# A change to a kernel

A Trainium2 kernel in Tile. Each change is traced through the code before it is run; then its result is given, and at the end why.

## The inputs

From the reference program:

~~~python
D_MODEL = 1024
BATCH = 1
SEQ = 1024
DEPTH = 1
N_MEM = 256
D_MIX = D_MODEL
ML_HEADS = 4
ML_DH = D_MIX // 2 // ML_HEADS
ML_W = ML_HEADS * ML_DH
ML_CHUNK = 64
CONV_W = 4
FX_HEADS = 8
FX_DH = (D_MIX - ML_W) // FX_HEADS
FX_W = FX_HEADS * FX_DH
Q_BLOCK = 128
X_HEADS = 4
X_DH = D_MODEL // X_HEADS
D_FF = 4 * D_MODEL
EPS = 1e-6
IN_SIZES = (2 * ML_W, ML_W, ML_W, ML_HEADS, ML_HEADS, FX_W, FX_W, FX_W, FX_HEADS)
IN_COLS = 4 * ML_W + 2 * ML_HEADS + 3 * FX_W + FX_HEADS
kernel_name = "hymba_mlstm_fox_hybrid"
_drawn_inputs = setup_inputs
def setup_inputs(seed: int = 0) -> dict:
    key = jax.random.key(seed)
    ks = jax.random.split(key, 24)
    f32 = jnp.float32
    def w(k, shape, fan_in):
        return jax.random.normal(k, shape, f32) * (fan_in ** -0.5)
    def gain(k, shape):
        return 1.0 + 0.1 * jax.random.normal(k, shape, f32)
    def small(k, shape):
        return 0.01 * jax.random.normal(k, shape, f32)
    return {
        "x": jax.random.normal(ks[0], (BATCH, SEQ, D_MODEL), f32),
        "mem": jax.random.normal(ks[1], (BATCH, N_MEM, D_MODEL), f32),
        "ln1": gain(ks[2], (DEPTH, D_MODEL)),
        "w_in": w(ks[3], (DEPTH, D_MODEL, IN_COLS), D_MODEL),
        "ml_conv_w": w(ks[4], (DEPTH, CONV_W, 2 * ML_W), CONV_W),
        "ml_conv_b": small(ks[5], (DEPTH, 2 * ML_W)),
        "ml_b_i": small(ks[6], (DEPTH, ML_HEADS)),
        "ml_b_f": 3.0 + 0.1 * jax.random.normal(ks[7], (DEPTH, ML_HEADS), f32),
        "ml_norm": gain(ks[8], (DEPTH, ML_W)),
        "fx_b_f": 3.0 + 0.1 * jax.random.normal(ks[9], (DEPTH, FX_HEADS), f32),
        "w_out": w(ks[10], (DEPTH, D_MIX, D_MODEL), D_MIX),
        "ln_x": gain(ks[11], (DEPTH, D_MODEL)),
        "ln_mem": gain(ks[12], (DEPTH, D_MODEL)),
        "w_xq": w(ks[13], (DEPTH, D_MODEL, D_MODEL), D_MODEL),
        "w_xkv": w(ks[14], (DEPTH, D_MODEL, 2 * D_MODEL), D_MODEL),
        "w_xo": w(ks[15], (DEPTH, D_MODEL, D_MODEL), D_MODEL),
        "ln2": gain(ks[16], (DEPTH, D_MODEL)),
        "w_ff1": w(ks[17], (DEPTH, D_MODEL, D_FF), D_MODEL),
        "w_ff2": w(ks[18], (DEPTH, D_FF, D_MODEL), D_FF),
        "ln_f": gain(ks[19], (D_MODEL,)),
    }
def setup_inputs(seed=0):
    import zlib
    import numpy as np
    out = dict(_drawn_inputs(seed))
    spreads = {}
    factors = {'ml_conv_b': 8.0,
     'ml_b_i': 64.0,
     'ml_b_f': 30.192,
     'fx_b_f': 31.696,
     'ln_x': 5.23,
     'ln_mem': 3.704}
    for name, (base, spread) in spreads.items():
        noise = np.random.default_rng([zlib.crc32(name.encode()), seed]).standard_normal(out[name].shape)
        drawn = base * np.exp(spread * noise) if base else spread * noise
        out[name] = __import__('jax').numpy.asarray(drawn.astype(out[name].dtype))
    for name, factor in factors.items():
        out[name] = (out[name] * factor).astype(out[name].dtype)
    return out
~~~

## The kernel

This version passes the check below.

~~~python
from contextlib import ExitStack
import numpy as np
import concourse.bass as bass
import concourse.tile as tile
from concourse import mybir
from concourse._compat import with_exitstack
F32 = mybir.dt.float32
F32R = mybir.dt.float32r
AF = mybir.ActivationFunctionType
ALU = mybir.AluOpType
PSUM = bass.MemoryType.PSUM
DRAM = bass.MemoryType.DRAM
P = 128
T = 1024
TH = 512
D = 1024
KT = D // P
NM = 256
MLH = 4
FXH = 8
FXD = 64
XH = 4
DFF = 4096
KX = 1
CA, CB = {0: (2, 2), 1: (1, 2), 2: (1, 4)}[KX]
EPS = 1e-6
BIG = 1e30
def log1p_poly(degree=11):
    n = 400
    t = np.cos(np.pi * (np.arange(n) + 0.5) / n)
    x = (t + 1) / 2
    c = np.polynomial.chebyshev.Chebyshev.fit(x, np.log1p(x) / x, degree - 1, domain=[0, 1])
    return [float(v) for v in c.convert(kind=np.polynomial.Polynomial).coef[::-1]]
@with_exitstack
def hybrid_layer(ctx: ExitStack, tc: tile.TileContext, a: dict, out: bass.AP):
    nc = tc.nc
    v, s, g = nc.vector, nc.scalar, nc.gpsimd
    pool = ctx.enter_context(tc.tile_pool(name="sb", bufs=1))
    psum = ctx.enter_context(tc.tile_pool(name="ps", bufs=1, space=PSUM))
    dram = ctx.enter_context(tc.tile_pool(name="dr", bufs=1, space=DRAM))
    count = [0]
    def name(tag):
        count[0] += 1
        return f"{tag}_{count[0]}"
    def sb(tag, shape, bufs, dt=F32):
        return pool.tile(shape, dt, tag=tag, name=name(tag), bufs=bufs)
    def act(dt=F32R):
        return sb("act", [P, 8, TH], 6, dt)
    BUFS = dict(a=1, b=2, c=2, d=2, e=2, f=2, p=2, y=1)
    def w4(shape=(P, 1024), dt=F32):
        t = sb("w4", [P, 1024], 9, dt)[: shape[0]]
        return t.rearrange("p (a b) -> p a b", b=shape[2]) if len(shape) == 3 else t
    def z4():
        return sb("z4", [P, T + 3], 2)
    def w2(tag, n=512, dt=F32, p=P):
        return sb("r_" + tag, [P, 512], BUFS[tag], dt)[:p, :n]
    def col(tag, n=1, bufs=3):
        return sb("c_" + tag, [P, 8], bufs)[:, :n]
    def ps_tile(tag, bufs, width=512):
        return psum.tile([P, width], F32, tag=tag, name=name(tag), bufs=bufs)
    def sc():
        return ps_tile("sc", 2, 1024)
    def tp():
        return ps_tile("tp", 2)
    def ov_():
        return ps_tile("ov", 1)
    turn = [0]
    banks = ["tp", "mm", "tp"]
    def mm():
        tag = banks[turn[0] % len(banks)]
        turn[0] += 1
        return ps_tile(tag, 1 if tag == "mm" else 2)
    def const(n, shape, dt=F32):
        return pool.tile(shape, dt, tag=n, name=n, bufs=1)
    load = nc.sync.dma_start
    ones = const("ones", [P, 1])
    g.memset(ones, 1.0)
    ident = const("ident", [P, P])
    g.memset(ident, 1.0)
    g.affine_select(out=ident, in_=ident, pattern=[[-1, P]], compare_op=ALU.is_equal, fill=0.0, base=0, channel_multiplier=1)
    BF16 = mybir.dt.bfloat16
    identb = const("identb", [P, P], BF16)
    v.tensor_copy(identb, ident)
    causal = const("causal", [P, P], BF16)
    g.memset(causal, 0.0)
    g.affine_select(out=causal, in_=causal, pattern=[[-1, P]], compare_op=ALU.is_ge, fill=-BIG, base=0, channel_multiplier=1)
    half = const("half", [P, 8])
    g.memset(half, -0.5)
    vec = const("vec", [P, a["vec"].shape[1]])
    def split(hi, lo, src, scale=None):
        if scale is None:
            s.activation(hi, src, AF.Copy)
            v.tensor_tensor(out=lo, in0=src, in1=hi.bitcast(F32), op=ALU.subtract)
        else:
            s.activation(hi, src, AF.Copy, scale=scale)
            v.scalar_tensor_tensor(out=lo, in0=src, scalar=scale, in1=hi.bitcast(F32), op0=ALU.mult, op1=ALU.subtract)
    aid = [v]
    spare = {}
    def rotate(*tags):
        spare[tags] = spare.get(tags, -1) + 1
        return w2(tags[spare[tags] % len(tags)])
    def weights(src, n=1024):
        return weight_parts(weight_load(src, n))
    def weight_load(src, n=1024):
        raw = sb("wr", [P, 1024], 2)[:, :n]
        load(raw, src)
        return raw
    def weight_parts(raw):
        n = raw.shape[1]
        hi = sb("wh", [P, 1024], 3, F32R)[:, :n]
        lo = sb("wl", [P, 1024], 3, F32R)[:, :n]
        parts = 2 if aid[0] is g else 1
        for i in range(parts):
            c = slice(i * n // parts, (i + 1) * n // parts)
            s.activation(hi[:, c], raw[:, c], AF.Copy)
        for i in range(parts):
            c = slice(i * n // parts, (i + 1) * n // parts)
            aid[0].tensor_tensor(out=lo[:, c], in0=raw[:, c], in1=hi[:, c].bitcast(F32), op=ALU.subtract)
        return hi, lo
    def mm3(ps, w, x, first, last):
        nc.tensor.matmul(ps, w[1], x[0], start=first, stop=False)
        nc.tensor.matmul(ps, w[0], x[1], start=False, stop=False)
        nc.tensor.matmul(ps, w[0], x[0], start=False, stop=last)
    def both(pair, f):
        return f(pair[0]), f(pair[1])
    def rsqrt_cols(out_, sums, scale, n):
        var = col("var", n)
        v.tensor_scalar(out=var, in0=sums, scalar1=scale, scalar2=EPS, op0=ALU.mult, op1=ALU.add)
        y = col("y", n)
        g.tensor_tensor(out=y, in0=var, in1=half[:, :n], op=ALU.pow)
        t = col("t", n)
        v.tensor_tensor(out=t, in0=y, in1=y, op=ALU.mult)
        v.tensor_tensor(out=t, in0=t, in1=var, op=ALU.mult)
        v.tensor_scalar(out=t, in0=t, scalar1=-0.5, scalar2=1.5, op0=ALU.mult, op1=ALU.add)
        v.tensor_tensor(out=out_, in0=y, in1=t, op=ALU.mult)
    def spread(ps, cols, n):
        for t in range(n):
            nc.tensor.matmul(ps[:, t * P : (t + 1) * P], cols[:, t : t + 1].broadcast_to([P, P]), ident, start=True, stop=True)
    def sum_cols(ps, src, n):
        for t in range(n):
            nc.tensor.matmul(ps[:, t : t + 1], src[:, t * P : (t + 1) * P], ones, start=True, stop=True)
    def square_sum(acc, x, first, by=s, add=v):
        sq = acc if first else w2("c")[:, : x.shape[-1]]
        if by is s:
            s.activation(sq, x, AF.Square)
        else:
            by.tensor_tensor(out=sq, in0=x, in1=x, op=ALU.mult)
        if not first:
            add.tensor_tensor(out=acc, in0=sq, in1=acc, op=ALU.add)
    def rsqrt_row(acc, r, nt, parts=1):
        ps = ov_()
        for t in range(nt):
            for e in range(parts):
                at = (e * nt + t) * P
                nc.tensor.matmul(ps[:, t : t + 1], acc[:, at : at + P], ones, start=e == 0, stop=e == parts - 1)
        rsqrt_cols(r, ps[:, :nt], 1.0 / D, nt)
        rb = ov_()
        spread(rb, r, nt)
        return rb[:, : nt * P]
    def norm_spread(x):
        acc = w2("b")
        for k in range(KT):
            square_sum(acc, x[:, k], k == 0)
        return rsqrt_row(acc, col("r", 4), 4)
    def norm_split(x, gain, hi, lo):
        rb = norm_spread(x)
        for k in range(KT):
            h = w2("f")
            v.scalar_tensor_tensor(out=h, in0=x[:, k], scalar=vec[:, gain + k : gain + k + 1], in1=rb, op0=ALU.mult, op1=ALU.mult)
            split(hi[:, k], lo[:, k], h)
    row = const("row", [P, T])
    rcol = const("rcol", [P, 8])
    def proj(w, x, tiles, kn=KT, order=None, into=None):
        wv = both(w, lambda t: t.rearrange("p (k c) -> p k c", k=kn))
        for half, n in order or [(hf, n) for n in range(tiles) for hf in range(2)]:
            ps = mm() if into is None else into
            for k in range(kn):
                mm3(ps, both(wv, lambda t: t[:, k, n * P : (n + 1) * P]), both(x[half], lambda t: t[:, k]), k == 0, k == kn - 1)
            yield n, half, ps
    VEC = {}
    at = 0
    for n_, w_ in (("ln1", 8), ("ln_x", 8), ("ln_mem", 8), ("ln2", 8), ("ln_f", 8), ("conv_w", 32), ("conv_b", 8), ("ml_norm", 4), ("b_i", 1), ("b_f", 1)):
        VEC[n_] = at
        at += w_
    load(vec, a["vec"])
    kxd = dram.tile([XH, P, 2, 2, NM], F32, name="kxd")
    vxd = dram.tile([XH, P, 2, 2, NM], F32, name="vxd")
    hmd = dram.tile([P, 2, KT, NM], F32, name="hmd")
    row_m = const("row_m", [P, NM])
    rcol_m = const("rcol_m", [P, 2])
    def mem_prepare():
        acc = w2("b")
        for i in range(KT // 2):
            raw = w2("f")
            load(raw.rearrange("p (k c) -> p k c", k=2), a["mem"][:, 2 * i : 2 * i + 2])
            square_sum(acc, raw, i == 0)
            hi = w2("p", dt=F32R)
            for e in range(2):
                c = slice(e * NM, e * NM + NM)
                gain = vec[:, VEC["ln_mem"] + 2 * i + e :][:, 0:1]
                split(hi[:, c], raw[:, c].bitcast(F32R), raw[:, c], gain)
            for p_, t in enumerate((hi.bitcast(F32), raw)):
                load(hmd[:, p_, 2 * i : 2 * i + 2], t.rearrange("p (k c) -> p k c", k=2))
        s.activation(row_m, rsqrt_row(acc, rcol_m, 2, 2), AF.Copy)
    def mem_keys(hm, n):
        w = both(weights(a["w_xk"][n]), lambda t: t.rearrange("p (k c) -> p k c", k=KT))
        ps = mm()
        for k in range(KT):
            mm3(ps[:, :NM], both(w, lambda t: t[:, k]), (hm[:, 0, k], hm[:, 1, k]), k == 0, k == KT - 1)
        lo = w2("p", NM)
        with tc.high_priority():
            v.tensor_tensor(out=lo, in0=ps[:, :NM], in1=row_m, op=ALU.mult)
        hi = w2("p", NM, F32R)
        split(hi, lo.bitcast(F32R), lo)
        load(kxd[n // 2, :, 0, n % 2], hi.bitcast(F32))
        load(kxd[n // 2, :, 1, n % 2], lo)
    def mem_values(hm, hd):
        ws = [both(weights(a["w_xv"][hd, i]), lambda t: t.rearrange("p (k c) -> p k c", k=4)) for i in range(2)]
        for t in range(2):
            ps = mm()[:, :NM]
            for k in range(KT):
                x = (hm[:, 0, k, t * P : (t + 1) * P], hm[:, 1, k, t * P : (t + 1) * P])
                mm3(ps, x, both(ws[k // 4], lambda z: z[:, k % 4]), k == 0, k == KT - 1)
            o = w2("p", dt=F32R).rearrange("p (e c) -> p e c", e=2)
            with tc.high_priority():
                split(o[:, 0], o[:, 1], ps, rcol_m[:, t : t + 1])
            load(vxd[hd, :, :, t], o.bitcast(F32))
    xa = act(F32)
    xb = [w4((P, 2, TH)) for _ in range(4)]
    xs = [[xa[:, k] for k in range(KT)], [xb[k // 2][:, k % 2] for k in range(KT)]]
    h = [(act(), act()), (act(), act())]
    mv = (act(), act())
    def mv_sink(t, c, ps):
        split(mv[0][:, t, c * 256 : c * 256 + 256], mv[1][:, t, c * 256 : c * 256 + 256], ps, rcol[:, t : t + 1])
    def load_x(hf, i):
        for k in range(4 * i, 4 * i + 4):
            load(xs[hf][k], a["x"][:, k, hf * TH : hf * TH + TH])
    raws = []
    for i in range(2):
        raws.append(weight_load(a["w_mv"][0, i]))
        load_x(0, i)
    for i in range(2):
        load_x(1, i)
    wg_raw = z4()[:, : KT * 16].rearrange("p (k c) -> p k c", k=KT)
    load(wg_raw, a["w_gate"])
    accs = []
    ws = []
    tiles = []
    def cut_x(hf, i, by):
        for k in range(4 * i, 4 * i + 4):
            split(h[hf][0][:, k], h[hf][1][:, k], xs[hf][k], vec[:, VEC["ln1"] + k :][:, 0:1])
            if by is not None:
                square_sum(accs[hf], xs[hf][k], k == 0, by)
    def first_values(hf, i):
        for t in range(4):
            for k in range(4 * i, 4 * i + 4):
                x = both(h[hf], lambda z: z[:, k, t * P : (t + 1) * P])
                mm3(tiles[hf][t], x, both(ws[i], lambda z: z[:, k % 4]), k == 0, k == KT - 1)
    def factors(hf):
        s.activation(row[:, hf * TH : hf * TH + TH], rsqrt_row(accs[hf], rcol[:, 4 * hf : 4 * hf + 4], 4), AF.Copy)
    for hf in range(2):
        wide = sc()
        tiles.append([wide[:, 0:256], wide[:, 512:768], mm()[:, 0:256], mm()[:, 0:256]])
        accs.append(w2("b"))
    for i in range(2):
        cut_x(0, i, g)
        ws.append(both(weight_parts(raws[i]), lambda t: t.rearrange("p (k c) -> p k c", k=4)))
        first_values(0, i)
    factors(0)
    for i in range(2):
        cut_x(1, i, None)
    for t in range(4):
        mv_sink(t, 0, tiles[0][t])
    for i in range(2):
        first_values(1, i)
    for k in range(KT):
        square_sum(accs[1], xs[1][k], k == 0)
    factors(1)
    for t in range(4, 8):
        mv_sink(t, 0, tiles[1][t - 4])
    GW = 12
    wg = w4((P, KT, P), F32R)
    g.memset(wg.bitcast(F32), 0.0)
    for src, dst in ((slice(0, 4), 0), (slice(4, 16), 64)):
        n_ = src.stop - src.start
        split(wg[:, :, dst : dst + n_], wg[:, :, dst + 32 : dst + 32 + n_], wg_raw[:, :, src])
    lf = w4((GW, T))
    ii = w4((GW, T))
    for hf in range(2):
        ps = mm()
        for k in range(KT):
            for p_ in (1, 0):
                nc.tensor.matmul(ps, wg[:, k], h[hf][p_][:, k], start=k == 0 and p_ == 1, stop=k == KT - 1 and p_ == 0)
        sl = slice(hf * TH, hf * TH + TH)
        for dst, q, b in ((ii, 0, "b_i"), (lf, 64, "b_f")):
            t = w2("c", p=GW)
            s.activation(t, ps[q + 32 : q + 32 + GW], AF.Copy)
            v.tensor_tensor(out=t, in0=ps[q : q + GW], in1=t, op=ALU.add)
            v.tensor_tensor(out=t, in0=t, in1=row[:GW, sl], op=ALU.mult)
            v.tensor_scalar(out=dst[:, sl], in0=t, scalar1=vec[0:GW, VEC[b] : VEC[b] + 1], scalar2=None, op0=ALU.add)
    e = w4((GW, T))
    s.activation(e, lf, AF.Abs)
    s.activation(e, e, AF.Exp, scale=-1.0)
    poly = log1p_poly()
    q = w4((GW, T))
    v.tensor_scalar(out=q, in0=e, scalar1=poly[0], scalar2=poly[1], op0=ALU.mult, op1=ALU.add)
    v.tensor_tensor(out=q, in0=q, in1=e, op=ALU.mult)
    for c in poly[2:]:
        v.scalar_tensor_tensor(out=q, in0=q, scalar=c, in1=e, op0=ALU.add, op1=ALU.mult)
    v.scalar_tensor_tensor(out=lf, in0=lf, scalar=0.0, in1=q, op0=ALU.min, op1=ALU.subtract)
    on = w4((GW, T))
    g.memset(on, 1.0)
    cum = e
    v.tensor_tensor_scan(out=cum, data0=on, data1=lf, initial=0.0, op0=ALU.mult, op1=ALU.add)
    rel = q
    v.tensor_tensor(out=rel, in0=ii, in1=cum, op=ALU.subtract)
    run = ii
    v.tensor_tensor_scan(out=run[0:MLH], data0=rel[0:MLH], data1=rel[0:MLH], initial=0.0, op0=ALU.max, op1=ALU.max)
    top = lf
    v.tensor_tensor(out=top[0:MLH], in0=cum[0:MLH], in1=run[0:MLH], op=ALU.add)
    neg = on
    v.tensor_scalar(out=neg[0:MLH], in0=run[0:MLH], scalar1=-1.0, scalar2=None, op0=ALU.mult)
    rows = dram.tile([MLH, T], F32, name="rows")
    load(rows, neg[0:MLH])
    gcol = const("gcol", [P, 8, MLH])
    emc = const("emc", [P, 8, MLH])
    for dst, src in ((gcol, rel), (emc, top)):
        tps = ov_()
        for j in range(8):
            nc.tensor.transpose(tps[:, j * MLH : (j + 1) * MLH], src[0:MLH, j * P : (j + 1) * P], ident[:MLH, :MLH])
        s.activation(dst.rearrange("p a b -> p (a b)"), tps[:, : 8 * MLH], AF.Copy if dst is gcol else AF.Exp, scale=1.0 if dst is gcol else -1.0)
    decay = dram.tile([2, 2, GW, T], F32, name="decay")
    cut = (w4(dt=F32R)[:GW], w4(dt=F32R)[:GW])
    for sign in range(2):
        split(cut[0], cut[1], cum, 1.0 - 2.0 * sign)
        for p_ in range(2):
            load(decay[sign, p_], cut[p_].bitcast(F32))
    def token_major(w_src, sink, cs=(0, 1)):
        for c in cs:
            ws = [both(weights(w_src[c, i]), lambda t: t.rearrange("p (k c) -> p k c", k=4)) for i in range(2)]
            for t in range(8):
                hf, tt = divmod(t, 4)
                ps = mm()[:, 0:256]
                for k in range(KT):
                    x = both(h[hf], lambda z: z[:, k, tt * P : (tt + 1) * P])
                    mm3(ps, x, both(ws[k // 4], lambda z: z[:, k % 4]), k == 0, k == KT - 1)
                sink(t, c, ps)
    def conv_silu(n, hi, lo):
        w = weights(a["w_in"][n])
        z = z4()
        g.memset(z[:, 0:3], 0.0)
        for _, hf, ps in proj(w, h, 1):
            v.tensor_tensor(out=z[:, 3 + hf * TH : 3 + hf * TH + TH], in0=ps, in1=row[:, hf * TH : hf * TH + TH], op=ALU.mult)
        y = z4()[:, :T]
        cw = VEC["conv_w"] + 4 * n
        v.tensor_scalar(out=y, in0=z[:, 0:T], scalar1=vec[:, cw : cw + 1], scalar2=vec[:, VEC["conv_b"] + n : VEC["conv_b"] + n + 1], op0=ALU.mult, op1=ALU.add)
        for j in range(1, 4):
            v.scalar_tensor_tensor(out=y, in0=z[:, j : j + T], scalar=vec[:, cw + j : cw + j + 1], in1=y, op0=ALU.mult, op1=ALU.add)
        t = z[:, 0:T]
        s.activation(t, y, AF.Tanh, scale=0.5)
        v.scalar_tensor_tensor(out=y, in0=t, scalar=1.0, in1=y, op0=ALU.add, op1=ALU.mult)
        split(hi, lo, y, 0.5)
    mix = dram.tile([2, 2, P, KT, TH], F32, name="mix")
    def ml_head(hd, q, k, og):
        fac = col("fac", 8)
        nums = []
        dens = col("dens", 8)
        sqs = col("sqs", 8)
        for hf in range(2):
            nmb = w2("a")
            load(nmb, rows[hd : hd + 1, hf * TH : hf * TH + TH].broadcast_to([P, TH]))
            num = ov_()
            acc = w2("b")
            last = 4 * hf + 3
            for j in range(last + 1):
                d0 = max(0, j - 4 * hf)
                c0 = min(d0 * P, 256)
                if j % 2 == 0:
                    spp = sc()
                sp = spp[:, j % 2 * 512 : j % 2 * 512 + 512]
                ks = both(k, lambda z: z[:, j * P : (j + 1) * P])
                mm3(sp[:, c0:], ks, both(q, lambda z: z[:, hf * TH + c0 : hf * TH + TH]), True, True)
                wt = acc if j == 0 else w2("c")
                s.activation(wt[:, c0:], nmb[:, c0:], AF.Exp, bias=gcol[:, j, hd : hd + 1])
                if j >= 4 * hf:
                    n_ = d0 * P + P - c0
                    g.affine_select(out=wt[:, c0 : c0 + n_], in_=wt[:, c0 : c0 + n_], pattern=[[1, n_]], compare_op=ALU.is_ge, fill=0.0, base=c0 - d0 * P, channel_multiplier=-1)
                v.scalar_tensor_tensor(out=wt[:, c0:], in0=sp[:, c0:], scalar=float(P) ** -0.5, in1=wt[:, c0:], op0=ALU.mult, op1=ALU.mult)
                wh, wl = w2("d", dt=F32R), w2("e", dt=F32R)
                split(wh[:, c0:], wl[:, c0:], wt[:, c0:])
                if j:
                    g.tensor_tensor(out=acc[:, c0:], in0=wt[:, c0:], in1=acc[:, c0:], op=ALU.add)
                mm3(num[:, c0:], both(mv, lambda z: z[:, j, hd * P : (hd + 1) * P]), (wh[:, c0:], wl[:, c0:]), j == 0, j == last)
            nsb = w2("f")
            s.activation(nsb, num, AF.Copy)
            sq = w2("c")
            s.activation(sq, num, AF.Square)
            ps = sc()
            sum_cols(ps[:, 0:4], acc, 4)
            sum_cols(ps[:, 4:8], sq, 4)
            s.activation(dens[:, 4 * hf : 4 * hf + 4], ps[:, 0:4], AF.Abs)
            v.tensor_copy(sqs[:, 4 * hf : 4 * hf + 4], ps[:, 4:8])
            nums.append(nsb)
        v.tensor_tensor(out=dens, in0=dens, in1=emc[:, :, hd], op=ALU.max)
        rd = col("rd", 8)
        v.reciprocal(rd, dens)
        v.tensor_tensor(out=sqs, in0=sqs, in1=rd, op=ALU.mult)
        v.tensor_tensor(out=sqs, in0=sqs, in1=rd, op=ALU.mult)
        rsqrt_cols(fac, sqs, 1.0 / P, 8)
        v.tensor_tensor(out=fac, in0=fac, in1=rd, op=ALU.mult)
        for hf in range(2):
            fb = sc()[:, :TH]
            spread(fb, fac[:, 4 * hf : 4 * hf + 4], 4)
            y = nums[hf]
            v.scalar_tensor_tensor(out=y, in0=y, scalar=vec[:, VEC["ml_norm"] + hd : VEC["ml_norm"] + hd + 1], in1=fb, op0=ALU.mult, op1=ALU.mult)
            v.scalar_tensor_tensor(out=y, in0=og[:, hf * TH : hf * TH + TH], scalar=1.0, in1=y, op0=ALU.add, op1=ALU.mult)
            yh, yl = w2("y", dt=F32R), y.bitcast(F32R)
            split(yh, yl, y, 0.5)
            load(mix[hf, 0, :, hd], yh.bitcast(F32))
            load(mix[hf, 1, :, hd], yl.bitcast(F32))
    fqk = dram.tile([2, 2, 4, P, T], F32, name="fqk")
    def fx_project(which, n):
        w = weights(a["w_in"][12 + 4 * which + n])
        for _, hf, ps in proj(w, h, 1):
            lo = w2("p")
            v.scalar_tensor_tensor(out=lo, in0=ps, scalar=1.0 if which else FXD ** -0.5, in1=row[:, hf * TH : hf * TH + TH], op0=ALU.mult, op1=ALU.mult)
            hi = w2("p", dt=F32R)
            split(hi, lo.bitcast(F32R), lo)
            load(fqk[which, 0, n, :, hf * TH : hf * TH + TH], hi.bitcast(F32))
            load(fqk[which, 1, n, :, hf * TH : hf * TH + TH], lo)
    fv = []
    def fv_sink(t, c, ps):
        if c == 0:
            fv.append(w4((P, FXH, P), F32R))
        o = fv[t][:, 4 * c : 4 * c + 4]
        split(o[:, :, 0:FXD], o[:, :, FXD:], ps.rearrange("p (h c) -> p h c", h=4), rcol[:, t : t + 1])
    def ml_project(hd):
        q = (w4(dt=F32R), w4(dt=F32R))
        k = (w4(dt=F32R), w4(dt=F32R))
        conv_silu(hd, *q)
        conv_silu(MLH + hd, *k)
        og = w4()
        for _, hf, ps in proj(weights(a["w_in"][8 + hd]), h, 1):
            o = og[:, hf * TH : hf * TH + TH]
            v.tensor_tensor(out=o, in0=ps, in1=row[:, hf * TH : hf * TH + TH], op=ALU.mult)
            s.activation(o, o, AF.Tanh, scale=0.5)
        return q, k, og
    token_major(a["w_mv"], mv_sink, (1,))
    mem_prepare()
    ready = ml_project(0)
    for hd in range(MLH):
        ml_head(hd, *ready)
        if hd < MLH - 1:
            ready = ml_project(hd + 1)
        fx_project(0, hd)
        fx_project(1, hd)
    token_major(a["w_fv"], fv_sink)
    stacks = []
    for _ in range(2):
        t = act().rearrange("p a b -> p (a b)").rearrange("p (i c) -> p i c", i=4)
        g.memset(t[0:FXD, 2:4].bitcast(F32), 0.0)
        g.memset(t[32:34, 2].bitcast(F32), 1.0)
        g.memset(t[0:2, 3].bitcast(F32), 1.0)
        stacks.append(t)
    def fx_load(hd):
        n, e = divmod(hd, 2)
        hs = stacks[hd % 2]
        rng = slice(e * FXD, e * FXD + FXD)
        lo_, up = slice(0, FXD), slice(FXD, P)
        for rows_, i, which, part in ((lo_, 0, 0, 0), (up, 0, 0, 1), (lo_, 1, 1, 0), (up, 1, 1, 0), (up, 2, 0, 0), (up, 3, 1, 1)):
            load(hs[rows_, i].bitcast(F32), fqk[which, part, n, rng, :])
        for at_, i, sign in ((0, 2, 0), (32, 3, 1)):
            load(hs[at_ : at_ + 2, i].bitcast(F32), decay[sign, :, MLH + hd, :])
    def fx_scores(hd, hf):
        qs, kh, qs2, kl = (stacks[hd % 2][:, i] for i in range(4))
        pt = act(F32).rearrange("p a b -> p (a b)").rearrange("p (i c) -> p i c", i=4)
        for d in range(4):
            i = 4 * hf + d
            wid = (i + 1) * P
            it = slice(i * P, (i + 1) * P)
            mx, den, rden = col("mx"), col("den"), col("rden")
            sp = sc()
            for c0 in range(0, wid, 512):
                c1 = min(c0 + 512, wid)
                c2 = max(c1, c0 + 256)
                nc.tensor.matmul(sp[:, c0:c2], qs2[:, it], kl[:, c0:c2], start=True, stop=False)
                nc.tensor.matmul(sp[:, c0:c2], qs[:, it], kh[:, c0:c2], start=False, stop=c1 < wid)
            nc.tensor.matmul(sp[:, wid - P : wid], identb, causal, start=False, stop=True)
            v.tensor_reduce(out=mx, in_=sp[:, :wid], axis=mybir.AxisListType.X, op=ALU.max, negate=True)
            s.activation(pt[:, d, :wid], sp[:, :wid], AF.Exp, bias=mx, accum_out=den)
            v.reciprocal(rden, den)
            g.tensor_scalar(out=pt[:, d, :wid], in0=pt[:, d, :wid], scalar1=rden, scalar2=1.0, op0=ALU.mult, op1=ALU.mult)
        return pt
    def fx_values(hd, hf, pt, om):
        rng = slice(hd % 2 * FXD, hd % 2 * FXD + FXD)
        last = 4 * hf + 3
        ov = ov_()
        for j in range(last + 1):
            d0 = max(0, j - 4 * hf)
            c0 = min(d0 * P, 256)
            ps = tp()
            for d in range(d0, 4):
                nc.tensor.transpose(ps[:, d * P : (d + 1) * P], pt[:, d, j * P : (j + 1) * P], ident)
            ph, pl = w2("d", dt=F32R), w2("e", dt=F32R)
            if d0 == 3:
                g.memset(ph[:, 256:384].bitcast(F32), 0.0)
                g.memset(pl[:, 256:384].bitcast(F32), 0.0)
            split(ph[:, d0 * P :], pl[:, d0 * P :], ps[:, d0 * P :])
            vt = fv[j][:, hd]
            nc.tensor.matmul(ov[:, c0:], vt, pl[:, c0:], start=j == 0, stop=False)
            nc.tensor.matmul(ov[:, c0:], vt, ph[:, c0:], start=False, stop=j == last)
        t = w2("c")
        s.activation(t[0:FXD], ov[FXD:], AF.Copy)
        v.tensor_tensor(out=om[hf][rng], in0=ov[0:FXD], in1=t[0:FXD], op=ALU.add)
    x1d = dram.tile([2, P, KT, TH], F32, name="x1d")
    def mix_load(k0, k1, hf):
        t = act().rearrange("p (e k) c -> p e k c", e=2)
        for p_ in range(2):
            load(t[:, p_, : k1 - k0].bitcast(F32), mix[hf, p_, :, k0:k1])
        return [(t[:, 0, k], t[:, 1, k]) for k in range(k1 - k0)]
    def mix_tile(k, hf):
        t = z4()[:, :T].bitcast(F32R).rearrange("p (e c) -> p e c", e=2)
        for p_ in range(2):
            load(t[:, p_].bitcast(F32), mix[hf, p_, :, k])
        return t[:, 0], t[:, 1]
    def out_proj(w_src, src, hf, sink):
        kn = len(src)
        per = w_src.shape[2] // (kn * P)
        for n in range(KT):
            if n % per == 0:
                w = both(weights(w_src[n // per], kn * per * P), lambda t: t.rearrange("p (k c) -> p k c", k=kn))
            at_ = n % per * P
            ps = mm()
            for k in range(kn):
                mm3(ps, both(w, lambda t: t[:, k, at_ : at_ + P]), src[k], k == 0, k == kn - 1)
            sink(n, hf, ps)
    def half_sink(n, hf, ps):
        t = rotate("p", "a")
        load(t, a["x"][:, n, hf * TH : hf * TH + TH])
        with tc.high_priority():
            v.tensor_tensor(out=t, in0=ps, in1=t, op=ALU.add)
        load(x1d[hf, :, n], t)
    hm = act().rearrange("p a b -> p (a b)").rearrange("p (e k c) -> p e k c", e=2, k=KT)
    load(hm.bitcast(F32), hmd)
    mix_ml = [mix_load(0, MLH, 0)]
    banks[:] = ["mm"]
    fx_load(0)
    fx_load(1)
    MIXB = (6, 0)
    groups = [(hd, hf) for hd in range(FXH) for hf in range(2)]
    pts = {groups[0]: fx_scores(*groups[0])}
    for at, (hd, hf) in enumerate(groups):
        if at + 1 < len(groups):
            pts[groups[at + 1]] = fx_scores(*groups[at + 1])
        if hf and hd + 2 < FXH:
            fx_load(hd + 2)
        if (hd, hf) == MIXB:
            mix_ml.append(mix_load(0, MLH, 1))
        if hd % 2 == 0 and hf == 0:
            om = [w2("f"), w2("f")]
        fx_values(hd, hf, pts.pop((hd, hf)), om)
        if hd % 2:
            hi, lo = w2("y", dt=F32R), om[hf].bitcast(F32R)
            split(hi, lo, om[hf])
            load(mix[hf, 0, :, MLH + hd // 2], hi.bitcast(F32))
            load(mix[hf, 1, :, MLH + hd // 2], lo.bitcast(F32))
    aid[0] = g
    for n in range(8):
        mem_keys(hm, n)
    for n in range(XH):
        mem_values(hm, n)
    for hf in range(2):
        more = [mix_tile(k, hf) for k in range(MLH, MLH + KX)]
        out_proj(a["w_out_a"], mix_ml[hf] + more, hf, half_sink)
    aid[0] = v
    banks[:] = ["mm", "tp", "tp"]
    mix_fx = [mix_load(MLH + KX, KT, hf) for hf in range(2)]
    h2 = []
    for hf in range(2):
        hi, lo = act(), act()
        acc = w2("b")
        def full_sink(n, hf, ps):
            t = rotate("p", "d", "e")
            load(t, x1d[hf, :, n])
            v.tensor_tensor(out=t, in0=ps, in1=t, op=ALU.add)
            load(x1d[hf, :, n], t)
            split(hi[:, n], lo[:, n], t, vec[:, VEC["ln_x"] + n :][:, 0:1])
            square_sum(acc, t, n == 0, add=g)
        out_proj(a["w_out_b"], mix_fx[hf], hf, full_sink)
        s.activation(row[:, hf * TH : hf * TH + TH], rsqrt_row(acc, col("r", 4), 4), AF.Copy)
        h2.append((hi, lo))
    def cross_head(hd, hf, oh, ol):
        kx, vx = w4(dt=F32R), w4(dt=F32R)
        load(kx.bitcast(F32), kxd[hd].rearrange("p e k c -> p (e k c)"))
        load(vx.bitcast(F32), vxd[hd].rearrange("p e m c -> p (e m c)"))
        kx, vx = (t.rearrange("p (e k c) -> p e k c", e=2, k=2) for t in (kx, vx))
        vx_parts = (vx[:, 0], vx[:, 1])
        q = []
        qp = sc()
        for kk in range(2):
            t = w4(dt=F32R).rearrange("p (e c) -> p e c", e=2)
            for _, _, ps in proj(weights(a["w_xq"][2 * hd + kk]), h2, 1, order=[(hf, 0)], into=qp[:, kk * TH : kk * TH + TH]):
                qf = w2("f")
                v.scalar_tensor_tensor(out=qf, in0=ps, scalar=1.0 / 16.0, in1=row[:, hf * TH : hf * TH + TH], op0=ALU.mult, op1=ALU.mult)
                split(t[:, 0], t[:, 1], qf)
            q.append((t[:, 0], t[:, 1]))
        pts = [(w2("d", dt=F32R), w2("e", dt=F32R)) for _ in range(2)]
        pr = z4()[:, :T].rearrange("p (i c) -> p i c", i=4)
        den, rden, mxc = col("den", 4), col("rden", 4), col("mx", 4)
        sp = sc().rearrange("p (i c) -> p i c", i=4)
        for i in range(4):
            for kk in range(2):
                mm3(sp[:, i], both(q[kk], lambda z: z[:, i * P : (i + 1) * P]), (kx[:, 0, kk], kx[:, 1, kk]), kk == 0, kk == 1)
        v.tensor_reduce(out=mxc, in_=sp, axis=mybir.AxisListType.X, op=ALU.max, negate=True)
        for i in range(4):
            s.activation(pr[:, i], sp[:, i], AF.Exp, bias=mxc[:, i : i + 1], accum_out=den[:, i : i + 1])
        v.reciprocal(rden, den)
        for i in range(4):
            g.tensor_scalar(out=pr[:, i], in0=pr[:, i], scalar1=rden[:, i : i + 1], scalar2=1.0, op0=ALU.mult, op1=ALU.mult)
        for m in range(2):
            ps = tp()
            for i in range(4):
                nc.tensor.transpose(ps[:, i * P : (i + 1) * P], pr[:, i, m * P : (m + 1) * P], ident)
            split(*pts[m], ps)
        for kk in range(2):
            n = 2 * hd + kk
            ov = ov_()
            for m in range(2):
                mm3(ov, both(vx_parts, lambda z: z[:, m, kk * P : (kk + 1) * P]), pts[m], m == 0, m == 1)
            split(oh[:, n], ol[:, n], ov)
    os_ = []
    for hf in range(2):
        oh, ol = act(), act()
        for hd in range(XH):
            cross_head(hd, hf, oh, ol)
        os_.append((oh, ol))
    x2, h3 = [], []
    banks[:] = ["mm", "tp", "tp"]
    for hf in range(2):
        y = act(F32)
        for n in range(KT):
            for _, _, ps in proj(weights(a["w_xo"][n]), os_, 1, order=[(hf, 0)]):
                t = rotate("p", "y", "a")
                load(t, x1d[hf, :, n])
                v.tensor_tensor(out=y[:, n], in0=ps, in1=t, op=ALU.add)
        hi, lo = act(), act()
        norm_split(y, VEC["ln2"], hi, lo)
        h3.append((hi, lo))
        x2.append(y)
    NB = 8
    def ff_up(b):
        us = [(w4(dt=F32R), w4(dt=F32R)) for _ in range(4)]
        ws = {}
        order = [(n, hf) for n in range(4) for hf in range(2)]
        if b == 0:
            order = [(n, hf) for hf in range(2) for n in range(3)] + order[6:]
        for n, hf in order:
            if n not in ws:
                ws[n] = weights(a["w_ff1"][4 * b + n])
            for _, _, ps in proj(ws[n], h3, 1, order=[(hf, 0)]):
                sl = slice(hf * TH, hf * TH + TH)
                r = w2("b")
                s.activation(r, ps, AF.Relu)
                v.tensor_tensor(out=r, in0=r, in1=r, op=ALU.mult)
                split(us[n][0][:, sl], us[n][1][:, sl], r)
        return us
    def ff_down(b, us, halves):
        order = [(n, hf) for n in range(KT) for hf in halves]
        at = None
        for n, hf in order:
            if at != n // 2:
                at = n // 2
                w = both(weights(a["w_ff2"][b, at]), lambda t: t.rearrange("p (k c) -> p k c", k=4))
            ps = mm()
            for k in range(4):
                mm3(ps, both(w, lambda t: t[:, k, (n % 2) * P : (n % 2 + 1) * P]), both(us[k], lambda t: t[:, hf * TH : hf * TH + TH]), k == 0, k == 3)
            v.tensor_tensor(out=x2[hf][:, n], in0=ps, in1=x2[hf][:, n], op=ALU.add)
    for b in range(NB - 1):
        ff_down(b, ff_up(b), (0, 1))
    us = ff_up(NB - 1)
    w = {}
    ends = []
    def finish(acc, hf, c0, wid, parts):
        rb = rsqrt_row(acc, col("r", wid // P), wid // P, parts)
        at_ = slice(hf * TH + c0, hf * TH + c0 + wid)
        s.activation(row[:, at_], rb, AF.Copy)
        for k in range(0, KT, 2):
            y = x2[hf][:, k : k + 2, c0 : c0 + wid]
            by, rb_ = (v, rb) if k < (6 if c0 else 4 if hf else 0) else (g, row[:, at_])
            by.tensor_tensor(out=y, in0=y, in1=rb_.rearrange("p (o c) -> p o c", o=1).broadcast_to([P, 2, wid]), op=ALU.mult)
            load(out[:, k : k + 2, hf * TH + c0 : hf * TH + c0 + wid], y)
    for hf, c0, c1, order in ((0, 0, TH, range(KT)), (1, 0, 256, range(KT)), (1, 256, TH, (6, 7, 4, 5, 2, 3, 0, 1))):
        wid = c1 - c0
        parts = 1 if wid == TH else 2
        acc = w2("b")
        for n in order:
            if n // 2 not in w:
                w[n // 2] = both(weights(a["w_ff2"][NB - 1, n // 2]), lambda t: t.rearrange("p (k c) -> p k c", k=4))
            ps = mm()[:, :wid]
            for k in range(4):
                mm3(ps, both(w[n // 2], lambda t: t[:, k, (n % 2) * P : (n % 2 + 1) * P]), both(us[k], lambda t: t[:, hf * TH + c0 : hf * TH + c1]), k == 0, k == 3)
            y = x2[hf][:, n, c0:c1]
            v.tensor_tensor(out=y, in0=ps, in1=y, op=ALU.add)
            if n == order[-1] and parts == 2:
                s.activation(acc[:, wid:], y, AF.Square)
            else:
                square_sum(acc[:, :wid], y, n == order[0])
            s.activation(y, y, AF.Copy, scale=vec[:, VEC["ln_f"] + n :][:, 0:1])
            if hf == 0 or c0 == 0 and n < 2:
                if n % 2:
                    del w[n // 2]
            if ends and n == order[1]:
                finish(*ends.pop())
        ends.append((acc, hf, c0, wid, parts))
    finish(*ends.pop())
def _layout(i):
    f = lambda n: np.asarray(i[n])
    fm = lambda x: np.ascontiguousarray(x.T.reshape(8, 128, -1).transpose(1, 0, 2))
    vc = lambda x: x.reshape(-1, 128).T
    w_in = f("w_in")[0]
    o = np.cumsum([0, 1024, 512, 512, 4, 4, 512, 512, 512, 8])
    part = lambda n: w_in[:, o[n] : o[n + 1]]
    stat = lambda w, c=128: np.ascontiguousarray(w.reshape(w.shape[0] // 128, 128, w.shape[1] // c, c).transpose(2, 1, 0, 3)).reshape(w.shape[1] // c, 128, -1)
    mov = lambda w: np.ascontiguousarray(w.reshape(2, 4, 128, -1, 256).transpose(3, 0, 2, 1, 4)).reshape(-1, 2, 128, 1024)
    pad = lambda x: np.pad(x, (0, 128 - x.size))[:, None]
    vec = np.concatenate(
        [vc(f(n).reshape(-1)) for n in ("ln1", "ln_x", "ln_mem", "ln2", "ln_f")]
        + [f("ml_conv_w")[0].reshape(4, 8, 128).transpose(2, 1, 0).reshape(128, 32)]
        + [vc(f("ml_conv_b")[0]), vc(f("ml_norm")[0]), pad(f("ml_b_i")[0]), pad(np.concatenate([f("ml_b_f")[0], f("fx_b_f")[0]]))],
        axis=1,
    )
    xkv = f("w_xkv")[0]
    return {
        "x": fm(f("x")[0]),
        "mem": fm(f("mem")[0]),
        "vec": np.ascontiguousarray(vec),
        "w_gate": np.ascontiguousarray(np.concatenate([part(3), part(4), part(8)], axis=1).reshape(8, 128, 16).transpose(1, 0, 2)),
        "w_in": np.concatenate([stat(part(n)) for n in (0, 2, 5, 6)]),
        "w_mv": mov(part(1)),
        "w_fv": mov(part(7)),
        "w_out_a": stat(f("w_out")[0][: 128 * (MLH + KX)], 128 * CA),
        "w_out_b": stat(f("w_out")[0][128 * (MLH + KX) :], 128 * CB),
        "w_xq": stat(f("w_xq")[0]),
        "w_xk": stat(np.ascontiguousarray(xkv[:, :1024])),
        "w_xv": mov(xkv[:, 1024:]),
        "w_xo": stat(f("w_xo")[0]),
        "w_ff1": stat(f("w_ff1")[0]),
        "w_ff2": np.stack([stat(f("w_ff2")[0][512 * b : 512 * b + 512], 256) for b in range(8)]),
    }
def kernel(**inputs):
    import concourse.bacc as _bacc
    from concourse.bass_utils import run_bass_kernel_spmd as _run
    arrays = _layout(inputs)
    nc = _bacc.Bacc("TRN2", target_bir_lowering=False, num_devices=1)
    aps = {n: nc.dram_tensor(n, x.shape, mybir.dt.from_np(x.dtype), kind="ExternalInput").ap() for n, x in arrays.items()}
    out = nc.dram_tensor("out", [P, KT, T], F32, kind="ExternalOutput").ap()
    with tile.TileContext(nc, schedule_with_timeline_sim=True) as tc:
        hybrid_layer(tc, aps, out)
    r = _run(nc, [arrays], core_ids=[0])
    y = r.results[0]["out"]
    return np.ascontiguousarray(y.transpose(2, 1, 0)).reshape(1, T, D)
~~~

## The check

Each version is built for the chip and then run in the instruction-level simulator with its race detector on. The run must end, and the outputs must be finite and agree with the reference within bounds. A version can fail by a data race, a semaphore race, a deadlock, NaN or inf, wrong values, a read of memory that it has not written, or a refusal by the build. The simulator fills memory that was never written with NaN and refuses most reads of bytes that still belong to an earlier tile. Tile gives a tile its slot at its first write; tiles of one tag take their slots in the order in which the code first writes them, while other ready work may be reordered; a deadlock over slots is found when the kernel is built.

## Change 1, to the kernel above

~~~diff
--- before.py
+++ after.py
@@ -664,19 +664,109 @@
                 v.tensor_tensor(out=r, in0=r, in1=r, op=ALU.mult)
                 split(us[n][0][:, sl], us[n][1][:, sl], r)
         return us
-    def ff_down(b, us, halves):
-        order = [(n, hf) for n in range(KT) for hf in halves]
-        at = None
+    def pair(*tags):
+        if len(tags) == 1:
+            t = w4(dt=F32R).rearrange("p (k c) -> p k c", k=2)
+            return [t[:, 0], t[:, 1]]
+        return [w2(t, dt=F32R) for t in tags]
+    def ff_up7(b):
+        l11, l21, l22, lt1, lt2, lt3, lt4, h11, h21 = (pair("w") for _ in range(9))
+        ht1, ht2, ht3, ht4, h22 = pair("d", "d"), pair("e", "e"), pair("f", "f"), pair("p", "p"), pair("a", "y")
+        def sub(out_, x, y):
+            v.tensor_tensor(out=out_, in0=x, in1=y.bitcast(F32), op=ALU.subtract)
+        left_, right_ = {}, {}
+        ws = {}
+        order = [(n, hf) for n in range(4) for hf in range(2)]
+        if b == 0:
+            order = [(n, hf) for hf in range(2) for n in range(3)] + order[6:]
         for n, hf in order:
-            if at != n // 2:
-                at = n // 2
-                w = both(weights(a["w_ff2"][b, at]), lambda t: t.rearrange("p (k c) -> p k c", k=4))
-            ps = mm()
-            for k in range(4):
-                mm3(ps, both(w, lambda t: t[:, k, (n % 2) * P : (n % 2 + 1) * P]), both(us[k], lambda t: t[:, hf * TH : hf * TH + TH]), k == 0, k == 3)
-            v.tensor_tensor(out=x2[hf][:, n], in0=ps, in1=x2[hf][:, n], op=ALU.add)
+            if n not in ws:
+                ws[n] = weights(a["w_ff1"][4 * b + n])
+            for _, _, ps in proj(ws[n], h3, 1, order=[(hf, 0)]):
+                i, k = divmod(n, 2)
+                r = w2("b" if (i, hf) == (0, 1) else "c")
+                s.activation(r, ps, AF.Relu)
+                v.tensor_tensor(out=r, in0=r, in1=r, op=ALU.mult)
+                if (i, hf) == (0, 0):
+                    left_[k] = r
+                    split(h11[k], l11[k], r)
+                elif (i, hf) == (0, 1):
+                    right_[k] = r
+                    t = w2("c")
+                    sub(t, r, left_[k])
+                    split(ht1[k], lt1[k], t)
+                elif (i, hf) == (1, 0):
+                    split(h21[k], l21[k], r)
+                else:
+                    t = w2("c")
+                    sub(t, r, ht1[k])
+                    sub(t, t, lt1[k])
+                    split(ht2[k], lt2[k], t)
+                    split(h22[k], l22[k], r)
+                    sub(right_[k], r, right_[k])
+                    split(ht3[k], lt3[k], right_[k])
+                    sub(t, t, h21[k])
+                    sub(t, t, l21[k])
+                    split(ht4[k], lt4[k], t)
+        f = lambda hi, lo: [(hi[k], lo[k]) for k in range(2)]
+        return {1: f(h11, l11), 2: f(h21, l21), 3: f(h22, l22), 4: f(ht4, lt4), 5: f(ht1, lt1), 6: f(ht2, lt2), 7: f(ht3, lt3)}
+    def left(src):
+        q = weight_load(src).rearrange("p (q c) -> p q c", q=4)
+        q21, q11, q12, q22 = (q[:, i] for i in range(4))
+        sums = sb("wr", [P, 1024], 2).rearrange("p (q c) -> p q c", q=4)
+        s1, s2, s3, s4 = (sums[:, i] for i in range(4))
+        for o, x, y, op in ((s1, q21, q22, ALU.add), (s2, s1, q11, ALU.subtract), (s3, q11, q21, ALU.subtract), (s4, q12, s2, ALU.subtract)):
+            g.tensor_tensor(out=o, in0=x, in1=y, op=op)
+        hq = sb("z4", [P, T + 3], 2, F32R)[:, :768].rearrange("p (q c) -> p q c", q=3)
+        lq = sb("wl", [P, 1024], 3, F32R)[:, :768].rearrange("p (q c) -> p q c", q=3)
+        split(hq, lq, q[:, 1:])
+        hs, ls = (sb(t, [P, 1024], 3, F32R).rearrange("p (q c) -> p q c", q=4) for t in ("wh", "wl"))
+        split(hs, ls, sums)
+        f = lambda hi, lo, i: both((hi, lo), lambda t: t[:, i].rearrange("p (k c) -> p k c", k=2))
+        return {1: f(hq, lq, 0), 2: f(hq, lq, 1), 3: f(hs, ls, 3), 4: f(hq, lq, 2), 5: f(hs, ls, 0), 6: f(hs, ls, 1), 7: f(hs, ls, 2)}
+    def ff_down7(b, rights):
+        ahead = [left(a["w_ff2q"][b, 0])]
+        for m in range(4):
+            lefts = ahead.pop()
+            if m < 3:
+                ahead.append(left(a["w_ff2q"][b, m + 1]))
+            pa = sc()
+            pa, pc = pa[:, :TH], pa[:, TH:]
+            pb, pd = ov_(), ps_tile("mm", 1)
+            def product(ps, i, start):
+                for k in range(2):
+                    mm3(ps, both(lefts[i], lambda t: t[:, k]), rights[i][k], start and k == 0, k == 1)
+            def add(out_, x, by=v, op=ALU.add):
+                by.tensor_tensor(out=out_, in0=out_, in1=x, op=op)
+            x11, x12, x21, x22 = (x2[j][:, 2 * m + i] for i in range(2) for j in range(2))
+            product(pa, 1, True)
+            p1 = w2("b")
+            s.activation(p1, pa, AF.Copy)
+            product(pc, 5, True)
+            add(x22, pc)
+            product(pa, 2, False)
+            add(x11, pa)
+            if m:
+                product(pd, 4, True)
+                add(x21, pd, v, ALU.subtract)
+            product(pb, 6, True)
+            u2 = w2("c")
+            v.tensor_tensor(out=u2, in0=pb, in1=p1, op=ALU.add)
+            product(pc, 3, False)
+            add(x12, pc)
+            add(x12, u2, g)
+            product(pb, 7, False)
+            u3 = w2("c")
+            v.tensor_tensor(out=u3, in0=pb, in1=p1, op=ALU.add)
+            if not m:
+                product(pd, 4, True)
+                add(x21, pd, v, ALU.subtract)
+            add(x21, u3, g)
+            add(x22, u3, g)
+    banks[:] = ["tp"]
     for b in range(NB - 1):
-        ff_down(b, ff_up(b), (0, 1))
+        ff_down7(b, ff_up7(b))
+    banks[:] = ["mm", "tp", "tp"]
     us = ff_up(NB - 1)
     w = {}
     ends = []
@@ -695,7 +785,7 @@
         acc = w2("b")
         for n in order:
             if n // 2 not in w:
-                w[n // 2] = both(weights(a["w_ff2"][NB - 1, n // 2]), lambda t: t.rearrange("p (k c) -> p k c", k=4))
+                w[n // 2] = both(weights(a["w_ff2"][n // 2]), lambda t: t.rearrange("p (k c) -> p k c", k=4))
             ps = mm()[:, :wid]
             for k in range(4):
                 mm3(ps, both(w[n // 2], lambda t: t[:, k, (n % 2) * P : (n % 2 + 1) * P]), both(us[k], lambda t: t[:, hf * TH + c0 : hf * TH + c1]), k == 0, k == 3)
@@ -722,6 +812,7 @@
     part = lambda n: w_in[:, o[n] : o[n + 1]]
     stat = lambda w, c=128: np.ascontiguousarray(w.reshape(w.shape[0] // 128, 128, w.shape[1] // c, c).transpose(2, 1, 0, 3)).reshape(w.shape[1] // c, 128, -1)
     mov = lambda w: np.ascontiguousarray(w.reshape(2, 4, 128, -1, 256).transpose(3, 0, 2, 1, 4)).reshape(-1, 2, 128, 1024)
+    quarters = lambda w: np.ascontiguousarray(w.reshape(2, 2, 128, -1, 2, 128)[[0, 0, 1, 1], :, :, :, [1, 0, 0, 1]].transpose(3, 2, 0, 1, 4)).reshape(-1, 128, 1024)
     pad = lambda x: np.pad(x, (0, 128 - x.size))[:, None]
     vec = np.concatenate(
         [vc(f(n).reshape(-1)) for n in ("ln1", "ln_x", "ln_mem", "ln2", "ln_f")]
@@ -745,7 +836,8 @@
         "w_xv": mov(xkv[:, 1024:]),
         "w_xo": stat(f("w_xo")[0]),
         "w_ff1": stat(f("w_ff1")[0]),
-        "w_ff2": np.stack([stat(f("w_ff2")[0][512 * b : 512 * b + 512], 256) for b in range(8)]),
+        "w_ff2q": np.stack([quarters(f("w_ff2")[0][512 * b : 512 * b + 512]) for b in range(7)]),
+        "w_ff2": stat(f("w_ff2")[0][512 * 7 :], 256),
     }
 def kernel(**inputs):
     import concourse.bacc as _bacc
~~~

### Trace

1. Hunks in diff order.
- `pair`: returns two [P,512] F32R tiles, either halves of one `w4` slot or two `w2` tiles.
- `ff_up7`: nine `w4` pairs, plus d,d / e,e / f,f / p,p / a,y; temporaries in tags `b` and `c`; builds the right factors.
- `left`: raw and `sums` in `wr`; `hq` in `z4`; `lq` and `ls` in `wl`; `hs` in `wh`.
- `ff_down7`: PSUM `sc` (two banks), `ov`, `mm`; SBUF `b` and `c`; updates `x2`.
- `banks` set to `["tp"]`, then restored.
- Final block: `a["w_ff2"][n // 2]`.
- `_layout`: `quarters`, `w_ff2q`, smaller `w_ff2`.

2. Host layout. The [512,1024] block reshapes to (2,2,128,4,2,128) = (kb,k,p,m,ob,c). The index lists are separated by slices, so the paired axis goes first: (q,k,p,m,c). `transpose(3,2,0,1,4)` gives (m,p,q,k,c), reshaped to (4,128,1024). q0 = (kb0,ob1) = A21, q1 = A11, q2 = A12, q3 = A22, matching `q21, q11, q12, q22`. The stack is (7,4,128,1024), indexed `[b, m]` with b up to 6. `w_ff2` becomes (4,128,1024), indexed by n//2 in 0..3. Shapes and names agree.

3. Is the seven-product algebra right? S1=A21+A22, S2=S1-A11, S3=A11-A21, S4=A12-S2. On the right, T1=B12-B11, T2=B22-T1 (subtracting both `ht1` and `lt1`), T3=B22-B12, T4=T2-B21. The output side accumulates:
- x11 gets P1+P2.
- x12 gets (P5+P3)+(P6+P1).
- x21 gets -P4+(P1+P6+P7).
- x22 gets P5+(P1+P6+P7).

These are the Winograd sums. The generator yields (i,j) = (0,0),(0,1),(1,0),(1,1), matching `x11, x12, x21, x22`. No arithmetic fault appears.

4. PSUM. `sc` is 2×2 banks, `tp` 2, `ov` 1, `mm` 1: eight, unchanged. `pa` and `pc` are the two banks of one `sc` tile. `product(pa, 2, False)` issues no start, so the bits set by product 1 stay set and the chip adds; the Trainium skill's PSUM page says a matmul without `first_mm` adds where the bit is set and that a synchronised read mid-group is allowed. `pc` (5 then 3) and `pb` (6 then 7) follow the same pattern. Every VectorE op there has one PSUM input, and `add(..., g)` takes only `x2` and a `w2` tile, both SBUF, so GpSimd stays out of PSUM.

5. Does `left` run out of slots? With `ahead`, two lefts live at once would want four `wl` tiles against three. Sequence: lq0, ls0, lq1, ls1. ls1 waits for lq0 or ls0, whose readers are the products of m=0. Those need lefts 0, the rights, and `b`/`c` temporaries, none produced by left(1). In `z4`, hq0 and hq1 fill both slots and hq2 waits on m=0's products. In `wr`, raw0, sums0, raw1, sums1 alternate, each freed by its adds and splits. `wh` holds hs0, hs1 of three. This waits but forms no cycle.

6. Persistent tags. Nine `pair("w")` fill exactly the nine `w4` slots; the weights do not use `w4`. d, e, f, p take 2 of 2 each, a and y 1 of 1. Nothing in `ff_up7` or `ff_down7` takes further tiles from these tags. The next block's first writes wait for this block's products, which need nothing from the next block.

7. Temporaries for b≥1. Order (0,0),(0,1),(1,0),(1,1),(2,0)... Tag `c` has `c=2`.
- (0,0): `left_[0]` in slot 0.
- (0,1): r in `b`; t in slot 1; `sub(t, r, left_[k])` frees slot 0 afterwards.
- (1,0): `left_[1]` in slot 0; (1,1): t in slot 1.
- (2,1): r and t, two slots.

The peak is two. Tag `b`: `right_[0]`, `right_[1]`, two slots, until `split(ht3[k], lt3[k], right_[k])`. Here the counts fit.

8. Does b=0 fit as well? `if b == 0: order = [(n, hf) for hf in range(2) for n in range(3)] + order[6:]` gives (0,0),(1,0),(2,0),(0,1),(1,1),(2,1),(3,0),(3,1).
- (0,0): i=0, k=0; `r = w2("c")`, c#1, kept as `left_[0]`.
- (1,0): i=0, k=1; c#2, kept as `left_[1]`. Both `c` slots are taken.
- (2,0): i=1, hf=0; r is c#3, first written by `s.activation(r, ps, AF.Relu)`. It needs c#1 or c#2 released.
- (0,1): r in `b`; `t = w2("c")`, c#4; `sub(t, r, left_[k])` is the last reader of c#1 and also the first write of c#4.

9. Can c#1 or c#2 be freed by another path? Their readers are the square, the `split` into `h11`/`l11`, and the `sub` in (0,1) or (1,1). That `sub` writes c#4 or c#5. Tiles of one tag are first written in code order, so c#4 follows c#3. c#3 waits for the release of c#1 or c#2, which waits for c#4 or c#5, which waits for c#3. Suspending the order rule for c#3 does not help: c#4 needs a free `c` slot while c#1 and c#2 are both occupied, and its own write is the instruction that would free c#1.

10. Is the depth of `c` raised elsewhere? `w2` passes `BUFS[tag]`, and `BUFS = dict(a=1, b=2, c=2, ...)` is untouched. The tag choice `"b" if (i, hf) == (0, 1) else "c"` puts both left tiles in `c`. Reordering other ready work cannot help, since no other work releases those tiles. In the old `ff_up`, r was dead after its split, so this order was harmless there.

11. Remaining places. `hq` is 768 of 1027 columns and `sums` is 1024 wide, so no access leaves its tile. The final block's `ff_up` uses eight `w4` tiles and the restored banks. Nothing there would be met before the cycle.

12. Weighing: the algebra, layout and PSUM use hold. The slot cycle in tag `c` at the first call `ff_up7(0)` is certain on every schedule, and should be found while the kernel is built, as a deadlock over slots.

Verdict before the run: it deadlocks (chance of passing: 3 in 100).

### Result

The version deadlocked.

~~~text
DeadlockException: Deadlock detected!
Tile r_c_1802_9209 (needed by I-9210, InstActivation from kernel.py::688) is waiting for a slot of tag 'r_c' of pool 'sb' (bufs=2); all of that tag's slots are held by r_c_1792_9137, r_c_1797_9173.
Tile tp_1815_9326 (needed by I-9327, InstMatmult from kernel.py::121) is waiting for a slot of tag 'tp' of pool 'ps' (bufs=2); all of that tag's slots are held by tp_1801_9184, tp_1809_9278.
Tile wl_1829_9421 (needed by I-9423, InstTensorTensor from kernel.py::93) is waiting for a slot of tag 'wl' of pool 'sb' (bufs=3); all of that tag's slots are held by wl_1814_9323, wl_1823_9406, wl_1825_9410.
Tile wr_1838_9486 (needed by I-9487, InstDMACopy from kernel.py::106) is waiting for a slot of tag 'wr' of pool 'sb' (bufs=2); all of that tag's slots are held by wr_1826_9413, wr_1827_9415.
Tile r_b_1835_9437 (needed by I-9438, InstActivation from kernel.py::744) is waiting for a slot of tag 'r_b' of pool 'sb' (bufs=2); all of that tag's slots are held by r_b_1804_9239, r_b_1807_9271.
If the tiles on a line above must be live at the same time, raise bufs= for their tag or give some of them another tag.
  line 849, in kernel: with tile.TileContext(nc, schedule_with_timeline_sim=True) as tc:
~~~

## Trying a fix

Steps 8 and 9 found this fault: r_c_1802_9209, the Relu tile of (2,0), waits while r_c_1792_9137 and r_c_1797_9173, the two left tiles, hold both `c` slots. A repair must let one left tile die before the next is written; the b == 0 order alone decides that.

~~~diff
--- before.py
+++ after.py
@@ -679,5 +679,5 @@
         order = [(n, hf) for n in range(4) for hf in range(2)]
         if b == 0:
-            order = [(n, hf) for hf in range(2) for n in range(3)] + order[6:]
+            order = [(0, 0), (2, 0), (3, 0), (0, 1), (2, 1), (1, 0), (1, 1), (3, 1)]
         for n, hf in order:
             if n not in ws:
~~~

Block 0 still starts with three groups of half 0, but only one left tile lives in `c` beside a temporary, so two slots suffice. Weights 0, 2 and 3 fill `wh` and `wl`; weight 1 follows (0,1), which frees weight 0. Each right factor still comes after its inputs: (2,1) after (0,1), (3,1) after (1,1). The remaining risk is a fault in `ff_down7`, such as its reopened PSUM groups or its rounding, which the build failure hid. Chance of passing: 87 in 100.

The patched version stopped with an error in the simulator.

~~~text
RuntimeError: I-9446: start=False matmul into sc_1832_9428 outside an open accumulation group in that PSUM bank (none started, already stopped, or the data belongs to another group): missing start=True?
~~~

### A second try, on top of the first

The first fault is gone: the build finishes, and the fault it hid now shows in the simulator. I-9446 is a `start=False` matmul into `sc_1832_9428` outside an open group. `product` passes `k == 1` to `mm3` as `last`, so product 1 stops its group in `pa`; `product(pa, 2, False)` then adds to a stopped group, and is likely the refused one. `product(pc, 3, False)` and `product(pb, 7, False)` repeat the slip. A repair can start anew and add the first product elsewhere. Fresh groups need no read of an open group: `p1` already holds P1, `u2` holds P6+P1, and `pc` can be added to `x12` before P3 overwrites it.

~~~diff
--- before.py
+++ after.py
@@ -745,6 +745,8 @@
             product(pc, 5, True)
             add(x22, pc)
-            product(pa, 2, False)
+            add(x12, pc)
+            product(pa, 2, True)
             add(x11, pa)
+            add(x11, p1, g)
             if m:
                 product(pd, 4, True)
@@ -753,10 +755,10 @@
             u2 = w2("c")
             v.tensor_tensor(out=u2, in0=pb, in1=p1, op=ALU.add)
-            product(pc, 3, False)
+            product(pc, 3, True)
             add(x12, pc)
             add(x12, u2, g)
-            product(pb, 7, False)
+            product(pb, 7, True)
             u3 = w2("c")
-            v.tensor_tensor(out=u3, in0=pb, in1=p1, op=ALU.add)
+            v.tensor_tensor(out=u3, in0=pb, in1=u2, op=ALU.add)
             if not m:
                 product(pd, 4, True)
~~~

Every product now opens and stops its own group, and the sums stay the same: x11 gets P2+P1, x12 gets P5+P3+(P6+P1), and x21 and x22 share P7+(P6+P1). `u2` lives until `u3` is written, which fits the two `c` slots, and `p1` stays within `b`. GpSimd gains one add of SBUF tiles only. Left over are the rounding of the seven-product form against the bounds and any fault later than I-9446. Chance of passing: 88 in 100.

The patched version passed the check.

The last run confirms that both faults are gone for the check and the values fit the bounds; it was not run on a chip. The patch cures both, giving up the adding of products in PSUM. "Must let one left tile die before the next is written" and "the b == 0 order alone decides that" are false: another tag could hold a left tile, such as `z4`, which `ff_up7` does not use. A third `c` slot would break the cycle too, but it takes 2,048 bytes per partition, and by the printed shapes and depths only about 200 bytes are left of the 208 KiB that the Trainium skill's SBUF page gives as usable. No run tested one fresh group alone.

## Why change 1 failed

The rule stated with the check decides the first fault: tiles of one tag are first written in code order, and each needs a released slot. The old `ff_up` kept no `w2` tile past its group.

The second fault is in the groups. `mm3(ps, ..., start and k == 0, k == 1)` stops a group at the end of each product, and the simulator accepts a `start=False` matmul such as these only in an open group. Products 2, 3 and 7 added to groups that products 1, 5 and 6 had stopped. The old `ff_down` opened and stopped one group for each output tile.

This second objection is the check's. The Trainium skill's PSUM page says that setting `last_mm` has no observable effect on the hardware and that a matmul without `first_mm` adds where the bit is set. By that rule a chip would add here too, and the fresh groups cure the fault for the check.

On a chip. The build stops while the instructions are being ordered, so no program exists and nothing reaches a chip.

The trace in hindsight. The forecast of the deadlock was right. Steps 8 and 9 decided it, and step 10's `BUFS` reading matches the printed bufs=2. The later runs tested what the deadlock had hidden. Step 4 argued from the written-bits of the chip and did not weigh the stop flag, which the simulator follows as well; so step 12's finding that the PSUM use holds did not carry over to the check. The patched version bears out the layout of step 2 and the sums of step 3, with the additions moved out of PSUM, and it met no slot cycle in the tags of steps 5 and 6.

To carry over. When a change keeps tiles alive across iterations of a loop whose first trip uses a different order, count the live tiles per tag for that order too. Check whether the instruction that releases a slot must itself first write a tile of the same tag. Where a matmul adds to an earlier product, check also that no stop flag has closed that group, since the simulator refused such a matmul here.
